# A change to a kernel

A Trainium2 kernel in raw Bass. Each change is traced through the code before it is run; then its result is given, and at the end why.

## The inputs

From the reference program:

~~~python
D_MODEL = 1024
BATCH = 1
SEQ = 512
DEPTH = 2
N_HEADS = 16
HEAD_DIM = 64
ATTN_WIDTH = N_HEADS * HEAD_DIM
DILATED_PATTERNS = ((128, 1), (512, 4), (2048, 16))
N_GROUPS = len(DILATED_PATTERNS)
FOX_Q_BLOCK = 128
ROT_DIM = HEAD_DIM // 4
ROPE_THETA = 500000.0
D_FF = -(-8 * D_MODEL // (3 * 256)) * 256
RMS_EPS = 1e-6
NEG_INF = -1e30
N_MIXERS = 2
N_A_LAYERS = (DEPTH + 1) // 2
N_B_LAYERS = DEPTH // 2
N_LRU = (DEPTH + 1) // 2
N_RET = DEPTH // 2
D_RNN = 3 * D_MODEL // 2
N_GATE_BLOCKS = 16
BLOCK_W = D_RNN // N_GATE_BLOCKS
CONV_W = 4
C_RG = 8.0
RET_HEADS = D_MODEL // 256
QK_HEAD = 256
V_HEAD = 2 * QK_HEAD
QK_DIM = RET_HEADS * QK_HEAD
V_DIM = RET_HEADS * V_HEAD
CHUNK = 128
ROPE_BASE = 10000.0
GN_EPS = 1e-5
_drawn_inputs = setup_inputs
def setup_inputs(seed=0):
    out = dict(first_inputs(seed))
    for name, value in second_inputs(seed + 1).items():
        if name != "x":
            out[name + "_2"] = value
    return out
def setup_inputs(seed=0):
    import zlib
    import numpy as np
    out = dict(_drawn_inputs(seed))
    spreads = {}
    factors = {'a_norm': 3.685, 'b_norm': 3.298, 'lru_b_a_2': 8.0, 'lru_b_x_2': 7.492}
    for name, (base, spread) in spreads.items():
        noise = np.random.default_rng([zlib.crc32(name.encode()), seed]).standard_normal(out[name].shape)
        drawn = base * np.exp(spread * noise) if base else spread * noise
        out[name] = __import__('jax').numpy.asarray(drawn.astype(out[name].dtype))
    for name, factor in factors.items():
        out[name] = (out[name] * factor).astype(out[name].dtype)
    return out
~~~

## The kernel

This version passes the check below. Parts that the changes do not touch are left out, as marked.

~~~python
from contextlib import ExitStack
import numpy as np
import concourse.bass as bass
from concourse import mybir
F32 = mybir.dt.float32
F32R = mybir.dt.float32r
ALU = mybir.AluOpType
ACT = mybir.ActivationFunctionType
AX = mybir.AxisListType
P = 128
T = 512
TB = T // P
D = 1024
DT = D // P
# ... lines 15 to 24 left out
PHASES = [("A", 72), ("AO", 8), ("F0", 44), ("D0", 22), ("BF", 1), ("B", 24), ("BO", 8), ("F1", 44),
          ("D1", 22), ("L", 24), ("LG", 8), ("LO", 12), ("R", 48), ("RO", 16)]
# ... lines 27 to 32 left out
VEC = {}
_n = 0
for _name, _count in [("a_norm", 8), ("ffn0", 8), ("b_norm", 8), ("ffn1", 8), ("final", 8), ("pre0", 8),
                      ("post0", 8), ("pre1", 8), ("conv0", LT), ("conv1", LT), ("conv2", LT), ("conv3", LT),
                      ("conv_b", LT), ("b_a", LT), ("b_x", LT), ("lam", LT), ("b_f", 1)]:
    VEC[_name] = _n
    _n += _count
NVEC = _n
# ... lines 41 to 45 left out
def program(nc, ws, x, vec, cst, sel, turn_a, turn_r, decay, post1, out):
    with ExitStack() as ctx:
        def sem(name):
            return ctx.enter_context(nc.semaphore(name))
# ... lines 50 to 57 left out
        R = sb("R", [P, DT, T])
        operand_at = top[0]
        XH = sb("XH", [P, DT, T], F32R)
        XL = sb("XL", [P, DT, T], F32R)
# ... lines 62 to 65 left out
        VC = sb("VC", [P, NVEC])
        GV = sb("GV", [P, 2, DT])
# ... lines 68 to 71 left out
        SQS = sb("SQS", [P, T])
# ... lines 73 to 93 left out
        A_O = a("A_O", [P, 4, 4, T])
# ... lines 95 to 113 left out
        XTOK = sb("XTOK", [P, TB, D], at=arena)
# ... lines 115 to 124 left out
        B_O = a("B_O", [P, DT, T])
# ... lines 126 to 155 left out
        L_O = sb("L_O", [P, DT, T], at=tmp)
# ... lines 157 to 171 left out
        R_ST = a("R_ST", [P, 64])
        base_qk = arena + 2 * 16 * T * 4
        OUT = sb("OUT", [P, TB, D], at=base_qk)
        GAIN = sb("GAIN", [P, D], at=base_qk + 16384)
        R_T = [sb("R_T1", [P, 2, T], at=base_qk + 16384), sb("R_T2", [P, 2, T], at=base_qk + 16384 + 4096)]
        PS = ctx.enter_context(nc.psum_tensor("PS", [P, 8, 512], F32))
        ident = CST[:, IDENT:IDENT + P]
        ones = CST[:, ONES:ONES + P]
        landed = [sem(f"landed{i}") for i in range(RING)]
# ... lines 181 to 189 stand in the diff
        sq_mul, sq_sum = sem("sq_mul"), sem("sq_sum")
        stat_done, rb_var, rb_std, rb_ready = sem("stat_done"), sem("rb_var"), sem("rb_std"), sem("rb_ready")
        tab_ready = sem("tab_ready")
        rot_a, rot_sh, rot_m, qk_ready, v_ready = (
            sem("rot_a"), sem("rot_sh"), sem("rot_m"), sem("qk_ready"), sem("v_ready"))
        s_done, max_done, nm_ready, p_ready = sem("s_done"), sem("max_done"), sem("nm_ready"), sem("p_ready")
        t_done, pt_copied, pv_done, o_copied = sem("t_done"), sem("pt_copied"), sem("pv_done"), sem("o_copied")
        st_turned, st_copied, st_step, st_exp, st_z = (
            sem("st_turned"), sem("st_copied"), sem("st_step"), sem("st_exp"), sem("st_z"))
        bc_done, bc_used, y_sum = sem("bc_done"), sem("bc_used"), sem("y_sum")
        g_ready, u_ready, sg_ready, gs_ready, ht_ready, hh_ready, hl_ready = (
            sem("g_ready"), sem("u_ready"), sem("sg_ready"), sem("gs_ready"), sem("ht_ready"), sem("hh_ready"),
            sem("hl_ready"))
        fz_done, lf_step, lf_exp, nc_ready, cb_done, cb_ready, dg_ready = (
            sem("fz_done"), sem("lf_step"), sem("lf_exp"), sem("nc_ready"), sem("cb_done"), sem("cb_ready"),
            sem("dg_ready"))
        bq_ready = sem("bq_ready")
        xr_ready, xc_ready, conv_step, ch_ready, cl_ready = (
            sem("xr_ready"), sem("xc_ready"), sem("conv_step"), sem("ch_ready"), sem("cl_ready"))
        lg_ready, lsg_ready, lgs_ready = sem("lg_ready"), sem("lsg_ready"), sem("lgs_ready")
        ls_step, ls_exp, ls_ready = sem("ls_step"), sem("ls_exp"), sem("ls_ready")
        sig_done, ae_done, q_done, sqrt_done, xs_done, ix_done, bt_done, h_done, y_done = (
            sem("sig_done"), sem("ae_done"), sem("q_done"), sem("sqrt_done"), sem("xs_done"), sem("ix_done"),
            sem("bt_done"), sem("h_done"), sem("y_done"))
        lo_copied, post_mul = sem("lo_copied"), sem("post_mul")
        rt_turned, rt_ready = sem("rt_turned"), sem("rt_ready")
        rr_step, rr_ready, rv_ready, rg_ready, rsg_ready, rgs_ready = (
            sem("rr_step"), sem("rr_ready"), sem("rv_ready"), sem("rg_ready"), sem("rsg_ready"), sem("rgs_ready"))
        rs_done, rpt_ready, ro_done, gn_step, gn_std, gn_ready, rn_ready, ry_ready, yt_done, yh_ready, yl_ready = (
            sem("rs_done"), sem("rpt_ready"), sem("ro_done"), sem("gn_step"), sem("gn_std"), sem("gn_ready"),
            sem("rn_ready"), sem("ry_ready"), sem("yt_done"), sem("yh_ready"), sem("yl_ready"))
        ss_done, fin_step, fin_std, o_scaled, o_ready, out_done = (
            sem("ss_done"), sem("fin_step"), sem("fin_std"), sem("o_scaled"), sem("o_ready"), sem("out_done"))
# ... lines 223 to 301 left out
        def stat(m, kind, h, blocks):
            half, g = A_BODIES[m]
            row = 4 * (3 * half + g)
            if isinstance(blocks, slice):
# ... lines 306 to 311 left out
        rr_bn, gn_r = sem("rr_bn"), sem("gn_r")
        e_done, st_hi, sel_ready = sem("e_done"), sem("st_hi"), sem("sel_ready")
        gv_ready, post_sq, fold_step = sem("gv_ready"), sem("post_sq"), sem("fold_step")
        front_done, front_used, v_half, r_part = sem("front_done"), sem("front_used"), sem("v_half"), sem("r_part")
        z_step = sem("z_step")
        spread_ready, ms_ready, mg_step, w_diff, w_exp, w_ready = (
            sem("spread_ready"), sem("ms_ready"), sem("mg_step"), sem("w_diff"), sem("w_exp"), sem("w_ready"))
# ... lines 319 to 331 left out
            if u < U["F0"]:
                hf, q = divmod(u - U["AO"], 4)
                return rows_of(U["AO"] + 4 * (q // 2) + 2 * hf, 256 * (q % 2))
            return [ws[u]]
        LANDED = []
        for u in range(UNITS):
            LANDED.append(16 * len(source(u)) + (LANDED[u - RING] if u >= RING else 0))
# ... lines 339 to 347 stand in the diff
                parts = source(u)
                for i, part in enumerate(parts):
                    slot = WR[:, u % RING, :]
                    if len(parts) == 2:
                        slot = slot[:, 512 * i:512 * i + 512].rearrange("p (k c) -> p k c", k=2)
                    sp.dma_start(slot, part).then_inc(landed[u % RING], 16)
            for tb in range(TB):
                sp.wait_ge(o_ready, 2 * tb + 2)
                sp.dma_start(out[tb * P:(tb + 1) * P, :], OUT[:, tb, :]).then_inc(out_done, 16)
            sp.wait_ge(out_done, 16 * TB)
        @block.tensor
        def _(pe):
            def unit(u, kpair, hi, lo, bank, first, last, stationary, ready=None):
                s = u % RING
                pe.wait_ge(lo_ready, u + 1)
                for kk in range(2):
# ... lines 364 to 366 left out
                    for o in range(4):
                        if stationary:
                            cols = slice(kk * T + o * P, kk * T + (o + 1) * P)
                            pairs = [(WH[:, s, cols], hi[:, k, :]), (WH[:, s, cols], lo[:, k, :]),
                                     (WL[:, s, cols], hi[:, k, :])]
                        else:
                            cols = slice(kk * T, (kk + 1) * T)
# ... lines 374 to 386 left out
            def statistics(s, bank, groups=()):
                pe.wait_ge(sq_sum, 7 * (s + 1) if s < 6 else 7 * s)
                mm = pe.matmul(PS[:, bank, :], ones, SQS[:, :], start=True, stop=True)
                for g in groups:
                    for b in range(TB):
                        mm = pe.matmul(PS[:, bank + 1, 4 * g + b:4 * g + b + 1], token_block(SQS[:, :], g, b),
                                       ones[:, 0:1], start=True, stop=True)
                mm.then_inc(stat_done, 1)
            def x_ready(v):
                def wait(k):
                    pe.wait_ge(x_hi, 8 * v + k + 1)
                    pe.wait_ge(x_lo, 8 * v + k + 1)
                return wait
            def attention(items, item0, own, values_ready, Q, K, V, PR, PT, forget):
                other = 4 - own
                N = len(items)
                for n in range(N + 3):
                    if n < N:
                        h, segs = items[n]
                        rows = slice(HD * (h % 2), HD * (h % 2) + HD)
# ... lines 407 to 427 left out
                    if 0 <= m < N:
                        h, segs = items[m]
                        rows = slice(HD * (h % 2), HD * (h % 2) + HD)
# ... lines 431 to 434 left out
                        if pair >= 2 and h % 2 == 0:
                            pe.wait_ge(o_copied, PAIR0[0] + pair - 1)
                        for qb, kbs, c in segs:
                            for j, kb in enumerate(kbs):
                                mm = pe.matmul(PS[rows, own + pair % 2, qb * P:(qb + 1) * P],
                                               V[:, kb, h * HD:(h + 1) * HD],
                                               PT[:, m % 2, c + j * P:c + (j + 1) * P],
# ... lines 442 to 454 stand in the diff
                pe.matmul(PS[:, bank + o, :], WH[:, s, cols], lo[:, k, :], start=False, stop=False)
                return pe.matmul(PS[:, bank + o, :], WL[:, s, cols], hi[:, k, :], start=False, stop=last)
            def pair_unit(u, k0, hi, lo, bank, first, last, ready=None):
                pe.wait_ge(lo_ready, u + 1)
                for kk in range(4):
                    if ready is not None:
                        ready(k0 + kk)
# ... lines 462 to 467 left out
            def value_unit(u, j, g, half, first, last):
                cols = WH[:, u % RING, :], WL[:, u % RING, :]
                for kk in range(2):
                    wh, wl = (c[:, kk * T:(kk + 1) * T] for c in cols)
                    for o in (2 * half, 2 * half + 1):
                        xh = token_block(XH[:, 2 * j + kk, :], g, o)
                        xl = token_block(XL[:, 2 * j + kk, :], g, o)
                        pe.matmul(PS[:, o, :], xh, wh, start=first and kk == 0, stop=False)
                        pe.matmul(PS[:, o, :], xh, wl, start=False, stop=False)
                        mm = pe.matmul(PS[:, o, :], xl, wh, start=False, stop=last and kk == 1)
                return mm
            def projected(m):
                u, g = U["A"] + 12 * m, A_BODIES[m][1]
                for n in range(4):
                    if n >= 2:
# ... lines 483 to 488 stand in the diff
                for j in range(4):
                    pe.wait_ge(lo_ready, u + 8 + j + 1)
                    if j == 0:
                        pe.wait_ge(rot_sh, 8 * m + 6)
                    mm = value_unit(u + 8 + j, j, g, 0, j == 0, j == 3)
                    if j == 3:
# ... lines 495 to 500 left out
            def attend(e):
# ... lines 502 to 504 left out
                if kind == "scores":
                    m, i, h, segs, _ = item_of(e)
                    rows = slice(HD * (h % 2), HD * (h % 2) + HD)
# ... lines 508 to 525 left out
                elif kind == "merge":
# ... lines 527 to 530 left out
                    rows, cols = slice(32 * g, 32 * g + 8), slice(t * P, (t + 1) * P)
# ... lines 532 to 541 left out
                if item_of(e - 3):
                    m, i, h, segs, n = item_of(e - 3)
                    rows = slice(HD * (h % 2), HD * (h % 2) + HD)
# ... lines 545 to 563 left out
            for q in range(4):
# ... lines 565 to 568 left out
                half_unit = pair_unit(U["AO"] + q, 0, XH, XL, FIRST_BANK[q % 2], True, True, x_ready(1))
# ... lines 570 to 575 left out
            for q in range(4):
                if q < 2:
                    pe.wait_ge(r_part, 6 + 2 * q)
                else:
                    pe.wait_ge(r_done, 8 + 2 * q - 2)
# ... lines 581 to 586 left out
            def swiglu(layer, v, s):
                f, dn = U[f"F{layer}"], U[f"D{layer}"]
                for j in range(11):
# ... lines 590 to 594 left out
                    group(f + 4 * j, 4, XH, XL, 4 if j % 2 == 0 else 0, ready=x_ready(v),
# ... lines 596 to 606 left out
            pe.wait_ge(r_done, 21)
            pe.wait_ge(lo_ready, u + 1)
            for k in range(DT):
                x_ready(3)(k)
                cols = slice(k * P, (k + 1) * P)
                pe.matmul(PS[:, 4, :], WH[:, u % RING, cols], XH[:, k, :], start=k == 0, stop=False)
                pe.matmul(PS[:, 4, :], WH[:, u % RING, cols], XL[:, k, :], start=False, stop=False)
                mm = pe.matmul(PS[:, 4, :], WL[:, u % RING, cols], XH[:, k, :], start=False, stop=k == DT - 1)
# ... lines 615 to 625 left out
            for half in range(2):
                u = U["B"] + 12 * half
                own, other = body_banks(half), 4 - body_banks(half)
                group(u, 4, XH, XL, own, between=None if half else {1: lambda: statistics(2, 6, (0,))})
# ... lines 630 to 634 left out
                group(u + 4, 4, XH, XL, other)
                pe.wait_ge(bq_ready, 8 * half + 4)
                group(u + 8, 4, XH, XL, own, stationary=False)
# ... lines 638 to 649 left out
            pe.wait_ge(sel_in, 16)
            for t in range(DT):
# ... lines 652 to 654 left out
            for d in range(2):
                if d:
                    pe.wait_ge(bc_used, 8)
                group(U["BO"] + 4 * d, 4, XH, XL, 4 * d, ready=x_ready(4))
            swiglu(1, 5, 3)
            def two_norms():
                pe.wait_ge(sq_sum, 42)
                pe.matmul(PS[:, 6, :], ones, SQS[:, :], start=True, stop=True).then_inc(stat_done, 1)
                pe.matmul(PS[:, 7, :], ones, L_X[:, 1, :], start=True, stop=True).then_inc(stat_done, 1)
            for j in range(3):
                if j:
                    pe.wait_ge(xr_ready, 4 * j)
                group(U["L"] + 8 * j, 4, XH, XL, 0, ready=x_ready(6),
# ... lines 668 to 671 left out
                group(U["L"] + 8 * j + 4, 4, XH, XL, 4)
            pe.wait_ge(xr_ready, 12)
            pe.wait_ge(lg_ready, 12)
            for j in range(4):
                pe.wait_ge(ch_ready, 3 * j + 3)
                pe.wait_ge(cl_ready, 3 * j + 3)
                for which in range(2):
# ... lines 679 to 683 left out
                    for o in range(3):
                        blocks = [(n, i) for n, (i, oo) in enumerate(GATE_BLOCKS) if oo == o]
                        for n, i in blocks:
                            cols = slice(n * P, (n + 1) * P)
# ... lines 688 to 697 left out
            def post_sums(a, b):
                pe.wait_ge(lo_copied, 1)
                for k in range(a, b):
                    pe.wait_ge(post_sq, k + 1)
                    mm = pe.matmul(PS[:, 0, :], ones, L_G[:, k, :], start=k == 0, stop=k == DT - 1)
# ... lines 703 to 714 left out
            for h in range(RH):
                u = U["R"] + 12 * h
                own, other = own_banks(h), 4 - own_banks(h)
                group(u, 4, XH, XL, own, ready=x_ready(7),
# ... lines 719 to 723 left out
                group(u + 4, 4, XH, XL, other, stationary=False)
                pe.wait_ge(rr_step, 4 * h + 4)
                group(u + 8, 4, XH, XL, own, stationary=False)
# ... lines 727 to 742 left out
            def residual_turned():
                pe.wait_ge(yl_ready, 16)
                pe.wait_ge(yh_ready, 16)
                for b in range(TB):
                    if b >= 2:
                        pe.wait_ge(rt_ready, b - 1)
                    for k in range(DT):
                        mm = pe.transpose(PS[:, 4 + 2 * (b % 2) + k // 4, (k % 4) * P:(k % 4 + 1) * P],
                                          R[:, k, b * P:(b + 1) * P], ident)
# ... lines 752 to 760 left out
        def _(act):
            halved = [0]
            def split(end):
                for u in range(halved[0], min(end, UNITS)):
                    s = u % RING
                    act.wait_ge(landed[s], LANDED[u])
                    nc.scalar.activation(WH[:, s, :], WR[:, s, :], ACT.Copy).then_inc(hi_ready, 1)
                halved[0] = max(halved[0], end)
            def build_x(v, version, gain, before, ks=range(DT)):
                for k in ks:
                    act.wait_ge(r_done, 8 * version + k + 1)
                    if k == ks[0]:
                        act.wait_ge(unit_used, before)
                    nc.scalar.activation(XH[:, k, :], R[:, k, :], ACT.Copy,
                                         scale=VC[:, VEC[gain] + k:VEC[gain] + k + 1]).then_inc(x_hi, 1)
# ... lines 776 to 784 stand in the diff
                    act.wait_ge(nm_ready, n + 1)
                    for qb, kbs, c in segs:
                        w = slice(c, c + P * len(kbs))
                        x = nc.scalar.activation(A_P[:, n % 3, w], A_P[:, n % 3, w], ACT.Exp, bias=stat(m, 0, h, qb),
                                                 accum_out=stat(m, 1, h, qb))
                    x.then_inc(p_ready, 1)
                elif ENTRIES[e][0] == "weights":
                    act.wait_ge(w_diff, 2 * ENTRIES[e][1] + 2)
                    nc.scalar.activation(A_W, A_W, ACT.Exp).then_inc(w_exp, 1)
                elif ENTRIES[e][0] == "turn":
                    act.wait_ge(front_done, FRONT[e] + 1)
                    nc.scalar.activation(A_WH[0:96, :], PS[0:96, S_BANK + FRONT[e] % 2, :], ACT.Copy).then_inc(st_hi, 1)
                elif ENTRIES[e][0] == "merge":
                    _, half, t, j = ENTRIES[e]
# ... lines 799 to 807 stand in the diff
                    split(u + i // 2 + 4)
                    if m == 0 and i == 7:
                        root(0, T + 12)
                    if m == 1 and i == 0:
                        for g in range(3):
                            rows = slice(32 * g, 32 * g + 8)
                            nc.scalar.activation(A_SR[rows, :].rearrange("p (h j) -> p h j", h=8),
                                                 CST[rows, IDENT + 32 * g:IDENT + 32 * g + 8].unsqueeze(2)
                                                 .to_broadcast([8, 8, HD]), ACT.Copy).then_inc(sel_ready, 1)
                    for e in SPOT.get((m, i), ()):
                        attend(e)
                    if i >= 22:
# ... lines 820 to 826 left out
                        for b in (2 * i - 44, 2 * i - 43):
                            nc.scalar.activation(A_V[:, b, :], PS[:, b, :], ACT.Copy, scale=rstd_col(A_BODIES[m][1], b))\
# ... lines 829 to 832 left out
            for k in range(4):
                nc.scalar.activation(XH[:, k, :], A_Y[:, k, :], ACT.Copy).then_inc(x_hi, 1)
# ... lines 835 to 840 left out
            for q in range(4):
                split(ao + 4 + q + 4)
                build_x(2, 1, "ffn0", ao + 4, (2 * q, 2 * q + 1))
            def swiglu(layer, s):
# ... lines 845 to 847 left out
                for j in range(11):
# ... lines 849 to 855 left out
                    nc.scalar.activation(HH[:, 2 * j:2 * j + 2, :], F_U[:, :, :], ACT.Copy).then_inc(hh_ready, 1)
# ... lines 857 to 859 left out
            build_x(3, 2, "b_norm", d0, range(0, 4))
            split(d0 + 26)
            build_x(3, 2, "b_norm", d0, range(4, 8))
            split(U["BF"] + 7)
            root(2, T + 4)
            act.dma_start(B_SEL[:, :], sel).then_inc(sel_in, 16)
            split(U["BF"] + 9)
            act.wait_ge(lf_step, 3)
            nc.scalar.activation(B_E[:, :], B_A[:, :], ACT.Exp, scale=-1.0).then_inc(lf_exp, 1)
            def gate_copied(half, h):
# ... lines 870 to 873 left out
                nc.scalar.activation(B_CB[:, hh % 2, :], PS[:, body_banks(half) + 2 + h % 2, :], ACT.Copy)\
                    .then_inc(cb_ready, 1)
            for half in range(2):
# ... lines 877 to 882 left out
                for b in range(TB):
                    nc.scalar.activation(B_V[:, b, :], PS[:, body_banks(half) + b, :], ACT.Copy, scale=rstd_col(0, b))\
                        .then_inc(v_ready, 1)
                item0 = ITEM0[6 + half]
                for n, (h, segs) in enumerate(FORGET_ITEMS):
# ... lines 888 to 891 left out
                    w = slice(0, P * len(kbs))
# ... lines 893 to 897 left out
            for t in range(DT):
                act.wait_ge(bc_used, t + 1)
                nc.scalar.activation(XH[:, t, :], B_Q[:, t % 2, :], ACT.Copy).then_inc(x_hi, 1)
            split(U["BO"] + 8)
            split(U["F1"] + 4)
            build_x(5, 3, "ffn1", U["F1"])
# ... lines 904 to 906 left out
            for k in range(DT):
                act.wait_ge(r_done, 32 + k + 1)
                if k == 0:
                    act.wait_ge(unit_used, U["F1"] + 44)
                nc.scalar.activation(XH[:, k, :], R[:, k, :], ACT.Copy, scale=GV[:, 1, k:k + 1]).then_inc(x_hi, 1)
# ... lines 912 to 916 left out
            nc.scalar.activation(L_S[:, 1, :], L_S[:, 0, :], ACT.Exp, scale=-1.0).then_inc(ls_exp, 1)
            for j in range(3):
# ... lines 919 to 921 left out
                for o in range(4):
# ... lines 923 to 926 left out
                    nc.scalar.activation(L_XC[:, c % 2, :], L_XR[:, c % 2, 3:T + 3], ACT.Identity,
                                         scale=VC[:, VEC["conv3"] + c:VEC["conv3"] + c + 1],
                                         bias=VC[:, VEC["conv_b"] + c:VEC["conv_b"] + c + 1]).then_inc(xc_ready, 1)
                    act.wait_ge(conv_step, 3 * c + 3)
                    nc.scalar.activation(CH[:, c, :], L_XC[:, c % 2, :], ACT.Copy).then_inc(ch_ready, 1)
# ... lines 932 to 939 left out
            for j in range(5):
                i = j % 2
                if j < 4:
# ... lines 943 to 948 left out
                    for which, (dst, bias) in enumerate(((L_R2[i], "b_a"), (L_I2[i], "b_x"))):
                        act.wait_ge(unit_used, u + which + 1)
                        for o in range(3):
                            c = VEC[bias] + 3 * j + o
                            nc.scalar.activation(dst[:, o, :], PS[:, 4 * which + o, :], ACT.Sigmoid,
                                                 bias=VC[:, c:c + 1]).then_inc(sig_done, 1)
# ... lines 955 to 958 left out
                if j < 4:
# ... lines 960 to 962 left out
                    for o in range(3):
                        c = 3 * j + o
                        nc.scalar.activation(L_A2[i][:, o, :], L_R2[i][:, o, :], ACT.Exp, scale=L_S[:, 5, c:c + 1])\
                            .then_inc(ae_done, 1)
                    act.wait_ge(ae_done, 6 * j + 3)
                    for o in range(3):
                        c = 3 * j + o
                        nc.scalar.activation(L_R2[i][:, o, :], L_R2[i][:, o, :], ACT.Tanh, scale=L_S[:, 7, c:c + 1])\
# ... lines 971 to 973 left out
                if j:
                    act.wait_ge(y_done, j)
                    for o in range(3):
                        nc.scalar.activation(CH[:, 3 * (j - 1) + o, :], L_A2[1 - i][:, o, :], ACT.Copy)\
                            .then_inc(ch_ready, 1)
            split(U["LO"] + 10)
            for d in range(2):
# ... lines 981 to 983 left out
                for k in range(4 * d, 4 * d + 4):
                    nc.scalar.activation(L_G[:, k, :], PS[:, k, :], ACT.Square).then_inc(post_sq, 1)
                split(U["LO"] + 16) if d == 0 else None
            root(6)
            build_x(7, 6, "pre1", U["R"])
            act.wait_ge(post_mul, 8)
            act.dma_start(R_COS[:, :], turn_r[0]).then_inc(rotr_in, 16)
            act.dma_start(R_SIN[:, :], turn_r[1]).then_inc(rotr_in, 16)
            def outputs_high(h):
                for j in range(4):
                    act.wait_ge(yt_done, 4 * h + j + 1)
                    nc.scalar.activation(YH[:, 4 * h + j, :], PS[:, own_banks(h) + j, :], ACT.Copy)\
                        .then_inc(yh_ready, 1)
            for h in range(RH):
                u = U["R"] + 12 * h
# ... lines 999 to 1001 left out
                else:
                    act.wait_ge(r_done, 56)
                act.dma_start(R_D[:, :], decay[h]).then_inc(decay_in, 16)
# ... lines 1005 to 1013 left out
                for b in range(TB):
                    nc.scalar.activation(R_G[:, b, :], PS[:, other + b, :], ACT.Copy, scale=rstd_col(0, b))\
# ... lines 1016 to 1018 left out
                    nc.scalar.activation(R_SG[:, b % 2, :], PS[:, other + b, :], ACT.Sigmoid,
                                         scale=rstd_col(0, b)).then_inc(rsg_ready, 1)
# ... lines 1021 to 1024 left out
                for b in range(TB):
                    nc.scalar.activation(R_V[:, b, :], PS[:, own + b, :], ACT.Copy, scale=rstd_col(0, b))\
# ... lines 1027 to 1032 left out
                for b in range(TB):
                    if 4 * h + b >= 2:
                        act.wait_ge(ry_ready, 4 * h + b - 1)
                    nc.scalar.activation(R_SG[:, b % 2, :], PS[:, own + b, :], ACT.Identity,
                                         scale=R_ST[:, 12 + b:13 + b], bias=R_ST[:, 16 + b:17 + b])\
# ... lines 1038 to 1041 left out
            act.dma_start(GAIN[:, :], post1.partition_broadcast(P)).then_inc(gain_in, 16)
            split(U["RO"] + 12)
            for d in range(2):
                act.wait_ge(unit_used, U["RO"] + 8 * (d + 1))
                for b in range(TB):
                    if 4 * d + b:
                        act.wait_ge(ss_done, 4 * d + b)
                    nc.scalar.activation(R_PT[:, 0:T], PS[:, 4 * d + b, :], ACT.Square,
# ... lines 1050 to 1054 left out
        def _(pool):
            def squares(s, src, ready, i=None):
                i = s if i is None else i
                for k in range(DT):
                    ready(k)
                    if k == 0:
                        if s:
                            pool.wait_ge(stat_done, s)
                        nc.gpsimd.tensor_tensor(SQS[:, :], src[:, 0, :], src[:, 0, :], ALU.mult).then_inc(sq_mul, 1)
                        continue
                    if 7 * i + k - 1:
                        pool.wait_ge(sq_sum, 7 * i + k - 1)
                    nc.gpsimd.tensor_tensor(SQT[:, :], src[:, k, :], src[:, k, :], ALU.mult).then_inc(sq_mul, 1)
                    pool.wait_ge(sq_mul, 8 * i + k + 1)
# ... lines 1069 to 1075 stand in the diff
                body = 3 * half + j
                pool.wait_ge(front_used, FRONT[e] + 1)
                if j == 1:
                    if half and t == 0:
                        pool.wait_ge(x_lo, 8 + 4)
                    nc.gpsimd.tensor_tensor(A_Y[:, t, :], A_O[:, (body - 1) % 4, t, :], A_O[:, body % 4, t, :], ALU.add)\
                        .then_inc(y_sum, 1)
                if j == 2:
                    pool.wait_ge(y_sum, 8 * half + 2 * t + 1)
                    nc.gpsimd.tensor_tensor(A_Y[:, t, :], A_Y[:, t, :], A_O[:, body % 4, t, :], ALU.add)\
                        .then_inc(y_sum, 1)
            def rotate(m, n):
# ... lines 1088 to 1093 left out
                nc.gpsimd.tensor_tensor(by_step(dst, g), steps_of(A_T1[:, r % 2, :], g), steps_of(A_SH[:, r % 2, :], g),
                                        ALU.add).then_inc(qk_ready, 1)
# ... lines 1096 to 1105 left out
            def swiglu(layer, s, version):
                squares(s, R, residual(version))
# ... lines 1108 to 1113 left out
            squares(2, R, residual(2))
# ... lines 1115 to 1117 left out
            for k in range(DT):
                pool.wait_ge(r_done, 32 + k + 1)
                first, n, m = SQS if k == 0 else SQT, 32 + 2 * k, 28 + 2 * k - 2
                second = L_X[:, 1, :] if k == 0 else L_X[:, 2, :]
                if k == 1:
                    pool.wait_ge(sq_mul, 34)
                if k >= 2:
                    pool.wait_ge(sq_sum, m)
                nc.gpsimd.tensor_tensor(first[:, :], R[:, k, :], R[:, k, :], ALU.mult).then_inc(sq_mul, 1)
                pool.wait_ge(sq_mul, n + 1)
                nc.gpsimd.tensor_tensor(second, first[:, :], GV[:, 0, k:k + 1].to_broadcast([P, T]), ALU.mult)\
                    .then_inc(sq_mul, 1)
                if k:
                    nc.gpsimd.tensor_tensor(SQS[:, :], SQS[:, :], SQT[:, :], ALU.add).then_inc(sq_sum, 1)
                    pool.wait_ge(sq_mul, n + 2)
                    nc.gpsimd.tensor_tensor(L_X[:, 1, :], L_X[:, 1, :], L_X[:, 2, :], ALU.add).then_inc(sq_sum, 1)
# ... lines 1134 to 1138 left out
            for j in range(4):
# ... lines 1140 to 1143 left out
                tiles, i = slice(3 * j, 3 * j + 3), j % 2
                nc.gpsimd.tensor_tensor(L_X[:, :, :], CH[:, tiles, :].bitcast(F32), CL[:, tiles, :].bitcast(F32),
                                        ALU.add).then_inc(xs_done, 1)
# ... lines 1147 to 1151 left out
            squares(7, R, residual(6), 6)
            for h in range(RH):
                for j in range(4):
# ... lines 1155 to 1158 left out
                    nc.gpsimd.tensor_tensor(R_QK[:, j, :], R_T[0][:, i, :], R_T[1][:, 1 - i, :],
                                            ALU.subtract if i == 0 else ALU.add).then_inc(rr_ready, 1)
        @block.vector
        def _(dve):
            tt, stt, ts = nc.vector.tensor_tensor, nc.vector.scalar_tensor_tensor, nc.vector.tensor_scalar
            lowered = [0]
            def split(end):
                for u in range(lowered[0], min(end, UNITS)):
                    s = u % RING
                    dve.wait_ge(hi_ready, u + 1)
                    tt(WL[:, s, :], WR[:, s, :], WH[:, s, :].bitcast(F32), ALU.subtract).then_inc(lo_ready, 1)
                lowered[0] = max(lowered[0], end)
            def x_low(v, gain, k):
                dve.wait_ge(x_hi, 8 * v + k + 1)
                dve.wait_ge(r_done, 8 * VERSION[v] + k + 1)
                stt(XL[:, k, :], R[:, k, :], VC[:, VEC[gain] + k:VEC[gain] + k + 1], XH[:, k, :].bitcast(F32),
                    ALU.mult, ALU.subtract).then_inc(x_lo, 1)
            VERSION = {0: 0, 2: 1, 3: 2, 5: 3, 6: 5, 7: 6}
            def r_inc(ins):
                ins.then_inc(r_done, 1)
            def variance(s, bank, width=T):
                dve.wait_ge(stat_done, s + 1)
                v = PS[:, bank:bank + 2, :].rearrange("p b t -> p (b t)")
                ts(RB[:, 0:width], v[:, 0:width], 1.0 / D, RMS_EPS, ALU.mult, ALU.add).then_inc(rb_var, 1)
# ... lines 1183 to 1186 left out
            def add_out(v, gain, end, unit_step, late=False):
                for d in range(2):
# ... lines 1189 to 1193 left out
                    for k in range(4 * d, 4 * d + 4):
                        r_inc(tt(R[:, k, :], R[:, k, :], PS[:, k, :], ALU.add))
                        if gain and k % 4 and not late:
                            x_low(v, gain, k - 1)
                    if gain and not late:
                        x_low(v, gain, 4 * d + 3)
                for k in range(DT if gain and late else 0):
                    x_low(v, gain, k)
            def attention_tail(items, n, item0, bank, PT, copy_out):
# ... lines 1203 to 1206 left out
                        dve.wait_ge(pv_done, item0 + m - 1)
                    w = width(items[m][1])
                    nc.vector.tensor_copy(PT[:, m % 2, 0:w], PS[:, bank + 2 + m % 2, 0:w]).then_inc(pt_copied, 1)
                m = n - 3
                if 0 <= m < len(items):
                    h = items[m][0]
# ... lines 1213 to 1229 stand in the diff
                    if g == 0:
                        return CST[:, BAND + P * (2 - len(kbs)):BAND + 2 * P]
                    return CST[:, BAND + P:BAND + 2 * P] if g == 1 else CST[:, CLASS:CLASS + P]
                return of
            def own_stats(half):
                row = 12 * half
# ... lines 1236 to 1238 left out
            def weigh(half):
# ... lines 1240 to 1248 left out
                tt(A_W[:, 0], A_M[:, :, :], nm0, ALU.subtract).then_inc(w_diff, 1)
                tt(A_W[:, 1:3], A_M[:, :, :].unsqueeze(1).to_broadcast([P, 2, TB, 8]), nm12, ALU.subtract)\
# ... lines 1251 to 1255 left out
                tt(A_M[:, :, :], A_DZ[:, 0, :, :], A_DZ[:, 1, :, :], ALU.add).then_inc(z_step, 1)
                dve.wait_ge(z_step, 4 * half + 3)
                tt(A_M[:, :, :], A_M[:, :, :], A_DZ[:, 2, :, :], ALU.add).then_inc(z_step, 1)
# ... lines 1259 to 1263 left out
            def y_low(t):
                dve.wait_ge(x_hi, 8 + 4 + t + 1)
                tt(A_YL[:, t, :], A_Y[:, t, :], A_YH[:, t, :].bitcast(F32), ALU.subtract).then_inc(x_lo, 1)
            def attend(e):
                kind, bank = ENTRIES[e][0], S_BANK + FRONT[e] % 2
                if kind == "scores":
# ... lines 1270 to 1272 left out
                    for qb, kbs, c in segs:
                        w = slice(c, c + P * len(kbs))
                        x = nc.vector.tensor_tensor_reduce(A_P[:, n % 3, w], PS[:, bank, w], mask(kbs), HD ** -0.5,
                                                           3 * MASKED, ALU.add, ALU.max, A_MX[:, n % 2, qb:qb + 1])
                    x.then_inc(front_used, 1)
                    dve.wait_ge(front_used, FRONT[e] + 1)
                    blocks = slice(segs[0][0], segs[-1][0] + 1)
# ... lines 1280 to 1294 left out
                elif kind == "turn":
                    dve.wait_ge(st_hi, ENTRIES[e][1] + 1)
                    tt(A_WL[0:96, :], PS[0:96, bank, :], A_WH[0:96, :].bitcast(F32), ALU.subtract)\
                        .then_inc(front_used, 1)
                elif kind == "merge":
# ... lines 1300 to 1302 left out
                    tt(A_O[:, slot, t, :], A_O[:, slot, t, :], PS[:, bank, :], ALU.mult).then_inc(front_used, 1)
# ... lines 1304 to 1312 left out
                if item_of(e - 3):
                    m, i, h, segs, n = item_of(e - 3)
                    if last_of_pair(m, i):
# ... lines 1316 to 1319 left out
                        nc.vector.tensor_copy(by_class(A_O[:, m % 4, h // 2, :], g), classes_of(PS[:, O_BANK, :], g))\
# ... lines 1321 to 1329 left out
            for m in range(6):
                u = U["A"] + 12 * m
                for i in range(24):
                    split(u + i // 2 + 4)
                    if m == 0 and i == 7:
                        variance(0, T_BANK, T + 12)
                        rstd(0, T + 12)
                        dve.wait_ge(rota_in, 32)
# ... lines 1338 to 1356 left out
            for k in range(4):
                dve.wait_ge(x_hi, 8 + k + 1)
                tt(XL[:, k, :], A_Y[:, k, :], XH[:, k, :].bitcast(F32), ALU.subtract).then_inc(x_lo, 1)
            for i in range(8):
# ... lines 1361 to 1363 left out
                if i % 2:
                    q = i // 2
                    dve.wait_ge(unit_used, ao + q + 1)
                    for d in range(2):
                        tt(R[:, 2 * q + d, :], R[:, 2 * q + d, :], PS[:, FIRST_BANK[q % 2] + d, :], ALU.add)\
# ... lines 1369 to 1372 left out
            for q in range(4):
# ... lines 1374 to 1376 left out
                for d in range(2):
                    r_inc(tt(R[:, 2 * q + d, :], R[:, 2 * q + d, :], PS[:, FIRST_BANK[q % 2] + d, :], ALU.add))
                if q:
                    x_low(2, "ffn0", 2 * q - 2)
                    x_low(2, "ffn0", 2 * q - 1)
            x_low(2, "ffn0", 6)
            x_low(2, "ffn0", 7)
            def swiglu(layer, s):
# ... lines 1385 to 1389 left out
                def low(j):
                    dve.wait_ge(hh_ready, 11 * layer + j + 1)
                    tt(HL[:, 2 * j:2 * j + 2, :], F_U[:, :, :], HH[:, 2 * j:2 * j + 2, :].bitcast(F32),
                       ALU.subtract).then_inc(hl_ready, 1)
# ... lines 1394 to 1424 left out
            step(ts(B_Z[:, :], B_Z[:, :], VC[0:NH, VEC["b_f"]:VEC["b_f"] + 1], None, ALU.add))
            step(stt(B_A[:, :], B_Z[:, :], -1.0, B_Z[:, :], ALU.mult, ALU.max))
            dve.wait_ge(lf_exp, 1)
            def log1p_half(e, s, w, q, stp):
                stp(ts(w, e, 2.0, None, ALU.add))
# ... lines 1430 to 1433 left out
                for odd in (15, 13, 11, 9, 7, 5, 3):
                    stp(stt(q, q, 1.0 / odd, w, ALU.add, ALU.mult))
                stp(stt(q, q, 1.0, s, ALU.add, ALU.mult))
            log1p_half(B_E[:, :], B_S[:, :], B_W[:, :], B_A[:, :], step)
            step(ts(B_Z[:, :], B_Z[:, :], 0.0, None, ALU.min))
            step(stt(B_A[:, :], B_A[:, :], 2.0, B_Z[:, :], ALU.mult, ALU.subtract))
            step(ts(B_A[:, :], B_A[:, :], 8.0, None, ALU.mult))
            step(nc.vector.memset(B_1[:, :], 1.0))
            nc.vector.tensor_tensor_scan(B_NC[:, :], B_1[:, :], B_A[:, :], 0.0, ALU.mult, ALU.add)\
                .then_inc(nc_ready, 1)
            def masked_gate(hh):
                dve.wait_ge(cb_ready, hh + 1)
                tt(B_DG[:, hh % 2, :].rearrange("p (b t) -> p b t", b=TB),
                   B_CB[:, hh % 2, :].rearrange("p (b t) -> p b t", b=TB),
                   CST[:, BAND + P:BAND + 2 * P].unsqueeze(1).to_broadcast([P, TB, P]), ALU.add).then_inc(dg_ready, 1)
            for half in range(2):
# ... lines 1450 to 1464 left out
                for n in range(len(FORGET_ITEMS) + 4):
                    if n < len(FORGET_ITEMS):
# ... lines 1467 to 1474 left out
                        diag = slice(qb * P, (qb + 1) * P)
                        ttr = nc.vector.tensor_tensor_reduce
                        if qb:
                            w = slice(0, qb * P)
                            ttr(B_P[:, n % 3, w], PS[:, other + n % 2, w], B_CB[:, hh % 2, w], HD ** -0.5, 3 * MASKED,
                                ALU.add, ALU.max, B_MX[:, hh, qb, 1:2])
                        ttr(B_P[:, n % 3, diag], PS[:, other + n % 2, diag], B_DG[:, hh % 2, diag], HD ** -0.5, 3 * MASKED,
                            ALU.add, ALU.max, B_MX[:, hh, qb, 0:1]).then_inc(max_done, 1)
# ... lines 1483 to 1496 left out
            for t in range(DT):
                dve.wait_ge(bc_done, t + 1)
                if t >= 2:
                    dve.wait_ge(x_lo, 8 * 4 + t - 1)
                tt(B_Q[:, t % 2, :], B_O[:, t, :], PS[:, 4 + t % 4, :], ALU.mult).then_inc(bc_used, 1)
                dve.wait_ge(x_hi, 8 * 4 + t + 1)
                tt(XL[:, t, :], B_Q[:, t % 2, :], XH[:, t, :].bitcast(F32), ALU.subtract).then_inc(x_lo, 1)
# ... lines 1504 to 1512 left out
            lam = VC[:, VEC["lam"]:VEC["lam"] + LT]
            nc.vector.memset(L_XR[:, :, 0:3], 0.0).then_inc(ls_ready, 1)
            dve.wait_ge(ls_ready, 1)
            for k in range(DT):
                dve.wait_ge(x_hi, 48 + k + 1)
                stt(XL[:, k, :], R[:, k, :], GV[:, 1, k:k + 1], XH[:, k, :].bitcast(F32), ALU.mult, ALU.subtract)\
                    .then_inc(x_lo, 1)
            lstep(stt(L_S[:, 0, :], lam, -1.0, lam, ALU.mult, ALU.max))
            split(U["L"] + 8)
            dve.wait_ge(stat_done, 6)
            ts(L_X[:, 0, :], PS[:, 6, :], 1.0 / D, RMS_EPS, ALU.mult, ALU.add).then_inc(rb_var, 1)
# ... lines 1524 to 1526 left out
            stt(RB[:, 0:T], L_X[:, 0, :], RMS_EPS, RB[:, 0:T], ALU.mult, ALU.add).then_inc(rb_var, 1)
            rstd(4)
            def after_first_inputs():
# ... lines 1530 to 1532 left out
                for k in range(DT):
                    c = VEC["final"] + k
                    r_inc(stt(R[:, k, :], R[:, k, :], VC[:, c:c + 1], L_X[:, 0, :], ALU.mult, ALU.mult))
                dve.wait_ge(ls_exp, 1)
                softplus()
            def softplus():
                log1p_half(L_S[:, 1, :], L_S[:, 2, :], L_S[:, 3, :], L_S[:, 4, :], lstep)
                lstep(ts(L_S[:, 2, :], lam, 0.0, None, ALU.min))
                lstep(stt(L_S[:, 3, :], L_S[:, 4, :], 2.0, L_S[:, 2, :], ALU.mult, ALU.subtract))
# ... lines 1542 to 1544 left out
            def convolve(c):
                for i in range(3):
# ... lines 1547 to 1550 left out
                    stt(L_XC[:, c % 2, :], L_XR[:, c % 2, i:i + T], VC[:, w:w + 1], L_XC[:, c % 2, :],
                        ALU.mult, ALU.add).then_inc(conv_step, 1)
            def conv_low(c):
                dve.wait_ge(ch_ready, c + 1)
                tt(CL[:, c, :], L_XC[:, c % 2, :], CH[:, c, :].bitcast(F32), ALU.subtract).then_inc(cl_ready, 1)
# ... lines 1556 to 1574 left out
            for j in range(5):
# ... lines 1576 to 1578 left out
                if j:
# ... lines 1580 to 1583 left out
                    for o in range(3):
                        nc.vector.tensor_tensor_scan(L_R2[1 - i][:, o, :], L_A2[1 - i][:, o, :], L_I2[1 - i][:, o, :],
                                                     0.0, ALU.mult, ALU.add).then_inc(h_done, 1)
# ... lines 1587 to 1596 left out
                if j < 4:
                    dve.wait_ge(ae_done, 6 * j + 6)
                    dve.wait_ge(e_done, j + 1)
                    stt(L_E2[i], L_E2[i], 1.0, L_R2[i], ALU.add, ALU.mult).then_inc(q_done, 1)
# ... lines 1601 to 1610 left out
            for k in range(DT):
                c = VEC["post0"] + k
                stt(L_O[:, k, :], L_O[:, k, :], VC[:, c:c + 1], RB[:, 0:T], ALU.mult, ALU.mult).then_inc(post_mul, 1)
# ... lines 1614 to 1621 left out
            dve.wait_ge(rotr_in, 32)
# ... lines 1623 to 1627 left out
            def outputs_low(h):
                for j in range(4):
                    dve.wait_ge(yt_done, 4 * h + j + 1)
                    dve.wait_ge(yh_ready, 4 * h + j + 1)
                    tt(YL[:, 4 * h + j, :], PS[:, own_banks(h) + j, :], YH[:, 4 * h + j, :].bitcast(F32),
                       ALU.subtract).then_inc(yl_ready, 1)
            for h in range(RH):
# ... lines 1635 to 1655 left out
                dve.wait_ge(decay_in, 16 * (h + 1))
# ... lines 1657 to 1670 left out
                ts(R_ST[:, 8:12], st[:, :, 1], GN_EPS, None, ALU.add).then_inc(gn_step, 1)
# ... lines 1672 to 1674 left out
                stt(R_ST[:, 16:20], st[:, :, 0], -1.0, R_ST[:, 12:16], ALU.mult, ALU.mult).then_inc(gn_ready, 1)
# ... lines 1676 to 1689 left out
            dve.wait_ge(gain_in, 16)
# ... lines 1691 to 1697 left out
            tt(R_ST[:, 8:12], R_ST[:, 0:4], R_ST[:, 4:8], ALU.add).then_inc(fin_step, 1)
            dve.wait_ge(fin_step, 1)
            ts(R_ST[:, 8:12], R_ST[:, 8:12], 1.0 / D, RMS_EPS, ALU.mult, ALU.add).then_inc(fin_step, 1)
# ... lines 1701 to 1704 left out
            for b in range(TB):
                for d in range(2):
                    w = slice(T * d, T * d + T)
                    stt(OUT[:, b, w], R[:, 4 * d + b, :], R_ST[:, 12 + b:13 + b], OUT[:, b, w],
                        ALU.mult, ALU.add).then_inc(o_ready, 1)
# ... lines 1710 to 1738 left out
def kernel(**inputs):
# ... lines 1740 to 1771 left out
    vec = np.zeros((P, NVEC), f32)
# ... lines 1773 to 1795 left out
~~~

## The check

Each version is built for the chip and then run in the instruction-level simulator with its race detector on. The run must end, and the outputs must be finite and agree with the reference within bounds. A version can fail by a data race, a semaphore race, a deadlock, NaN or inf, wrong values, a read of memory that it has not written, or a refusal by the build. The simulator fills memory that was never written with NaN and refuses most reads of bytes that still belong to an earlier tile.

## Change 1, to the kernel above

~~~diff
--- before.py
+++ after.py
@@ -181,9 +181,10 @@
         hi_ready = sem("hi_ready")
         lo_ready = sem("lo_ready")
         unit_used = sem("unit_used")
-        consts_in, x_in, rota_in, rotr_in, gain_in, decay_in, sel_in = (
-            sem("consts_in"), sem("x_in"), sem("rota_in"), sem("rotr_in"), sem("gain_in"), sem("decay_in"),
+        consts_in, vec_in, rota_in, rotr_in, gain_in, decay_in, sel_in = (
+            sem("consts_in"), sem("vec_in"), sem("rota_in"), sem("rotr_in"), sem("gain_in"), sem("decay_in"),
             sem("sel_in"))
+        x_half = [sem(f"x_half{i}") for i in range(2)]
         x_turned = sem("x_turned")
         r_done = sem("r_done")
         x_hi, x_lo = sem("x_hi"), sem("x_lo")
@@ -339,9 +340,11 @@
         block = ctx.enter_context(nc.Block())
         @block.sync
         def _(sp):
-            sp.dma_start(XTOK[:, :, :], x.rearrange("(b p) d -> p b d", p=P)).then_inc(x_in, 16)
             sp.dma_start(CST[:, :], cst).then_inc(consts_in, 16)
-            sp.dma_start(VC[:, :], vec).then_inc(consts_in, 16)
+            for i in range(2):
+                columns = slice(T * i, T * i + T)
+                sp.dma_start(XTOK[:, :, columns], x.rearrange("(b p) d -> p b d", p=P)[:, :, columns])\
+                    .then_inc(x_half[i], 16)
             for u in range(UNITS):
                 if u >= RING:
                     sp.wait_ge(unit_used, u - RING + 1)
@@ -442,13 +445,15 @@
                                                start=j == 0, stop=j == len(kbs) - 1)
                         mm.then_inc(pv_done, 1)
             PAIR0 = [0]
-            pe.wait_ge(x_in, 16)
-            pe.wait_ge(consts_in, 32)
+            pe.wait_ge(consts_in, 16)
             for k in range(DT):
+                if k % 4 == 0:
+                    pe.wait_ge(x_half[k // 4], 16)
                 for b in range(TB):
                     mm = pe.transpose(PS[:, k, b * P:(b + 1) * P], XTOK[:, b, k * P:(k + 1) * P], ident)
                 mm.then_inc(x_turned, 1)
-            pe.wait_ge(r_done, 8)
+            pe.wait_ge(r_done, 2)
+            pe.wait_ge(x_lo, 2)
             def weight_rows(s, kk, o, hi, lo, k, bank, first, last):
                 cols = slice(256 * kk + o * P, 256 * kk + (o + 1) * P)
                 pe.matmul(PS[:, bank + o, :], WH[:, s, cols], hi[:, k, :], start=first, stop=False)
@@ -483,6 +488,9 @@
                         pe.wait_ge(rot_sh, 8 * m + 2 * n - 2)
                     elif m:
                         pe.wait_ge(v_ready, 4 * m - 2 + 2 * n)
+                    else:
+                        pe.wait_ge(r_done, 2 * n + 2)
+                        pe.wait_ge(x_lo, 2 * n + 2)
                     for j in range(2):
                         yield from pair_unit(u + 2 * n + j, 4 * j, XH, XL, FIRST_BANK[n % 2], j == 0, j == 1,
                                              None if m or n else x_ready(0))
@@ -776,9 +784,10 @@
             def root(s, width=T):
                 act.wait_ge(rb_var, s + 1)
                 nc.scalar.activation(RB[:, 0:width], RB[:, 0:width], ACT.Sqrt).then_inc(rb_std, 1)
+            act.dma_start(VC[:, :], vec).then_inc(vec_in, 16)
             act.dma_start(A_COS[:, :], turn_a[0]).then_inc(rota_in, 16)
             act.dma_start(A_SIN[:, :], turn_a[1]).then_inc(rota_in, 16)
-            act.wait_ge(consts_in, 32)
+            act.wait_ge(vec_in, 16)
             def attend(e):
                 if item_of(e):
                     m, i, h, segs, n = item_of(e)
@@ -799,9 +808,16 @@
                     if half and j == 2:
                         act.wait_ge(y_sum, 8 + 2 * t + 2)
                         nc.scalar.activation(A_YH[:, t, :], A_Y[:, t, :], ACT.Copy).then_inc(x_hi, 1)
-            for u in range(4):
-                split(u + 1)
-                build_x(0, 0, "a_norm", 0, range(2 * u, 2 * u + 2))
+            for d in range(2):
+                for k in range(4 * d, 4 * d + 4):
+                    act.wait_ge(x_turned, k + 1)
+                    nc.scalar.activation(XH[:, k, :], PS[:, k, :], ACT.Copy,
+                                         scale=VC[:, VEC["a_norm"] + k:VEC["a_norm"] + k + 1]).then_inc(x_hi, 1)
+                split(d + 1)
+            split(3)
+            for k in range(DT):
+                act.wait_ge(r_done, k + 1)
+                nc.scalar.activation(A_O[:, k // 4, k % 4, :], R[:, k, :], ACT.Square).then_inc(sq_mul, 1)
             for m in range(6):
                 u = U["A"] + 12 * m
                 for i in range(24):
@@ -1069,7 +1085,12 @@
                     nc.gpsimd.tensor_tensor(SQS[:, :], SQS[:, :], SQT[:, :], ALU.add).then_inc(sq_sum, 1)
             def residual(version):
                 return lambda k: pool.wait_ge(r_done, 8 * version + k + 1)
-            squares(0, R, residual(0))
+            for k in range(1, DT):
+                pool.wait_ge(sq_mul, k + 1)
+                if k > 1:
+                    pool.wait_ge(sq_sum, k - 1)
+                so_far = A_O[:, 0, 0, :] if k == 1 else SQS[:, :]
+                nc.gpsimd.tensor_tensor(SQS[:, :], so_far, A_O[:, k // 4, k % 4, :], ALU.add).then_inc(sq_sum, 1)
             pool.wait_ge(tab_ready, 2)
             def merge(e):
                 _, half, t, j = ENTRIES[e]
@@ -1213,17 +1234,19 @@
                     if h % 2 and (m == len(items) - 1 or items[m + 1][0] != h):
                         dve.wait_ge(pv_done, item0 + m + 1)
                         copy_out(h // 2)
-            dve.wait_ge(consts_in, 32)
+            dve.wait_ge(vec_in, 16)
             final, pre0 = VC[:, VEC["final"]:VEC["final"] + DT], VC[:, VEC["pre0"]:VEC["pre0"] + DT]
             tt(GV[:, 0, :], final, final, ALU.mult).then_inc(gv_ready, 1)
             tt(GV[:, 1, :], final, pre0, ALU.mult).then_inc(gv_ready, 1)
-            for k in range(DT):
-                dve.wait_ge(x_turned, k + 1)
-                r_inc(nc.vector.tensor_copy(R[:, k, :], PS[:, k, :]))
-            for u in range(4):
-                split(u + 1)
-                x_low(0, "a_norm", 2 * u)
-                x_low(0, "a_norm", 2 * u + 1)
+            for d in range(2):
+                for k in range(4 * d, 4 * d + 4):
+                    dve.wait_ge(x_turned, k + 1)
+                    r_inc(nc.vector.tensor_copy(R[:, k, :], PS[:, k, :]))
+                    dve.wait_ge(x_hi, k + 1)
+                    c = VEC["a_norm"] + k
+                    stt(XL[:, k, :], PS[:, k, :], VC[:, c:c + 1], XH[:, k, :].bitcast(F32), ALU.mult, ALU.subtract)\
+                        .then_inc(x_lo, 1)
+                split(d + 1)
             swap = list(range(8, 16)) + list(range(8)) + list(range(16, 32))
             def masks(g):
                 def of(kbs):
~~~

### Trace

1. Hunks in order.
- Semaphores: `x_in` is replaced by `vec_in`; `x_half[0]` and `x_half[1]` are added, two more in total.
- SP: `CST` loads first on `consts_in`; the `VC` load leaves SP; `XTOK` loads as two column halves on `x_half[i]`.
- PE start: waits `consts_in` 16 and `x_half[k // 4]`; after the transposes it waits `r_done` 2 and `x_lo` 2 in place of `r_done` 8.
- PE `projected`: for m = 0, n < 2, it waits `r_done` and `x_lo` at `2 * n + 2`.
- ACT: issues the `VC` DMA on `vec_in` and waits `vec_in` 16 in place of `consts_in` 32.
- ACT: `XH[:, k, :]` is built from `PS[:, k, :]` after `x_turned`; squares of `R` go into `A_O` on `sq_mul`.
- Pool: `squares(0, ...)` is replaced by seven adds from `A_O` into `SQS` on `sq_sum`.
- DVE: waits `vec_in`; the copy of `PS[:, k, :]` into `R` is followed by `XL` built from `PS[:, k, :]`; `split(1)` and `split(2)`.

2. Loads. Half i covers columns 512i to 512i+511. Transposes k = 0..3 read columns 0..511 after `x_half[0]` 16, and k = 4..7 read 512..1023 after `x_half[1]` 16. `consts_in`, `vec_in` and each `x_half` now carry one DMA each, so 16 is the full count and no two transfers can fill one wait. `ident` is covered by `pe.wait_ge(consts_in, 16)`. `VC` is covered on ACT and DVE by `vec_in` 16.

3. PSUM bank k, producer. PE writes four transposes into `PS[:, k, ...]` and the last one carries `then_inc(x_turned, 1)`. `x_turned` reaches k+1 once bank k is whole: 1 for bank 0, 4 for bank 3, 8 for bank 7.

4. PSUM bank k, readers before the change. Only DVE read it, in `tensor_copy(R[:, k, :], PS[:, k, :])`. ACT's `build_x` and DVE's `x_low` both read `R` in SBUF, and `build_x` waited on `r_done`. That wait goes with the removed call.

5. PSUM bank k, readers after the change. There are three.
- ACT: `act.wait_ge(x_turned, k + 1)`, then `activation(XH[:, k, :], PS[:, k, :], ACT.Copy, ...)`.
- DVE: `dve.wait_ge(x_turned, k + 1)`, then `tensor_copy(R[:, k, :], PS[:, k, :])`.
- DVE: `dve.wait_ge(x_hi, k + 1)`, then `stt(XL[:, k, :], PS[:, k, :], ...)`.

Is ACT's read ordered with each DVE read? The `stt` follows `x_hi` k+1, which the ACT read itself increments on completion, so that pair is ordered. The `tensor_copy` stands before that wait.

6. The copy against the ACT read, by hand.
- k = 0: ACT's printed waits are `vec_in` 16 and `x_turned` 1. DVE's are `vec_in` 16 and `x_turned` 1. Both are released by the same increment and both read all 128 partitions and 512 columns of bank 0.
- k = 1: DVE has passed `x_hi` 1, which speaks of bank 0 only. ACT waits `x_turned` 2 and nothing from DVE. Bank 1 is again open to both.
- k = 4: ACT has run `split(1)`, which waits on `landed`. DVE has run `split(1)`, which waits `hi_ready` 1, an increment that precedes ACT's read of bank 4. No order follows.
- k = 7: DVE has seen `x_hi` 7, bank 6. ACT first waits on `r_done` only in the Square loop, after all eight reads.

The loop bodies are printed whole, and neither holds a wait that orders the pair. The Trainium skill, page "PSUM — Partial Sum Buffer", states that two different engines on one bank and quadrant at once raise `PSUM_COLLISION`, a ScalarE read against a VectorE read included, and that colliding readers mostly get wrong data. The pair is an unordered bank conflict on every k, first at bank 0.

7. PE's reuse of the banks. The first group now starts after `r_done` 2 and `x_lo` 2. `x_lo` k+1 comes from the last DVE reader of bank k, which follows `x_hi` k+1, so banks 0 and 1 are free of both readers. Trip n = 1 waits 4 and 4, which frees banks 2 and 3. In trip n = 0, `x_ready(0)` waits `x_hi` and `x_lo` up to k+1 = 8 across k0 = 0 and 4, so all eight banks are drained before that trip ends. `FIRST_BANK` is defined in lines left out. If its first entry is 0, the waits cover the first writes; the printed lines show no fault here.

8. Deadlock. PE transposes need only DMAs. ACT for d = 0 needs `x_turned` 1..4, then `landed`. DVE needs `x_turned`, `x_hi` and `hi_ready` 1, all issued on ACT ahead of any wait on DVE. ACT's Square loop waits `r_done` 1..8, and DVE reaches `r_done` 8 needing only `x_hi` 7 and `hi_ready` 1. DVE's `split(2)` needs `hi_ready` 2, issued before the Square loop. Units 2 and 3 are halved by `split(u + i // 2 + 4)` at m = 0, i = 0 on both engines, on ACT after the squares. No cycle forms.

9. Counts for the squares. The old `squares(0, ...)` gave 8 on `sq_mul` and 7 on `sq_sum`. ACT now gives 8 on `sq_mul` and Pool 7 on `sq_sum`, so `pe.wait_ge(sq_sum, 7 * (s + 1))` at s = 0 still means 7. Trip k = 1 waits `sq_mul` 2 and adds `A_O[:, 0, 0, :]` and `A_O[:, 0, 1, :]`. Trip k = 2 waits `sq_mul` 3 and `sq_sum` 1, which covers its read of `SQS`. Trip k = 7 waits 8 and 6 and reads `A_O[:, 1, 3, :]`, inside `[P, 4, 4, T]`. Pool's own later `sq_mul` increments come after its wait for 8, so the first eight values have a single producer.

10. `A_O` as scratch. Each slice is written under that name by a Square before Pool reads it. The Square for k follows `r_done` k+1, hence `x_turned` k+1. `XTOK` lies at `arena`, and the offset of `A_O` is set in lines left out. All eight ACT reads wait up to `x_turned` 8 before the first Square, so every transpose of `XTOK` has completed whatever the overlap. The later DVE write of attention output into `A_O` depends on `rstd(0)`, which follows `stat_done` 1 and `sq_sum` 7; the waits in between are left out.

11. Legality. The `stt` has one PSUM tensor input and one SBUF tensor input, with an SBUF pointer scalar; the same skill page allows VectorE one tensor input from PSUM. ScalarE may read PSUM. Pool's new operands, `A_O` and `SQS`, are in SBUF. The values are unchanged, since `R` is an fp32 copy of the same bank. `x_hi`, `x_lo` and `r_done` each still gain 8.

12. ACT dropped `consts_in`. Its later `CST` read for `A_SR` follows `x_turned`, which follows PE's wait on `consts_in` 16. DVE's mask reads are covered by the same chain.

13. Weighing. Loads, counts, operand rules and progress close on printed lines. One fault stands: ACT's read of `PS[:, k, :]` and DVE's `tensor_copy` from the same bank are released by the same `x_turned` value with nothing between them. The missing order holds on every schedule and is met at bank 0, right after the first four transposes. The forecast is a data race reported as a PSUM bank conflict. The remaining doubt is whether the detector flags two reads.

Verdict before the run: it fails with a data race (chance of passing: 17 in 100).

### Result

The version failed with a data race.

~~~text
PsumBankConflict: PSUM bank conflict (core 0): Activation READ(PS) and the earlier DVE READ(PS) both use PSUM bank 0, partitions 0-31, and nothing orders them: the earlier instruction is DVE instruction #3 and engine Activation is only synchronized with DVE instructions through #0.
Prior Instruction I-15416 : DVE TensorCopy wait:S[x_turned]>=1 out=[dt.float32@R_49_set:[[4096, 128], [1, 512]]] in=[dt.float32@PS_set:[[4096, 128], [1, 512]]]  update:S[r_done]++1
Current Instruction I-12854 : ACT Activation wait:S[x_turned]>=1 out=[dt.float32r@XH_50_set:[[4096, 128], [1, 512]]] in=[dt.float32@PS_set:[[4096, 128], [1, 512]], 0, dt.float32@VC_55_set:[[161, 128], [1, 1]], 0] func=ActivationFunctionType.Copy  update:S[x_hi]++1
~~~

## Trying a fix

Steps 5 and 6 found it: bank 0's earlier reader, DVE #3, is `tensor_copy` into `R`; the current one is ACT's `XH` read; both wait only `x_turned` 1. Waiting `x_hi` k+1 before the copy orders every bank, and the `stt` needs that wait anyway.

~~~diff
--- before.py
+++ after.py
@@ -1242,6 +1242,6 @@
                 for k in range(4 * d, 4 * d + 4):
                     dve.wait_ge(x_turned, k + 1)
+                    dve.wait_ge(x_hi, k + 1)
                     r_inc(nc.vector.tensor_copy(R[:, k, :], PS[:, k, :]))
-                    dve.wait_ge(x_hi, k + 1)
                     c = VEC["a_norm"] + k
                     stt(XL[:, k, :], PS[:, k, :], VC[:, c:c + 1], XH[:, k, :].bitcast(F32), ALU.mult, ALU.subtract)\
~~~

Both DVE reads of bank k now follow ACT's read, for all eight k. No count changes. ACT reaches `x_hi` 8 needing only `x_turned` and `landed`, and waits on `r_done` only afterwards, so no cycle forms. The remaining risk is a second fault behind the first: `FIRST_BANK`, whose values are left out, and the scratch use of `A_O`, whose neighbours are left out. PE's printed waits likely cover the banks. Chance of passing: 85 in 100.

The patched version passed the check.

The run confirms that ordering DVE's copy behind ACT's read closes the conflict (the patched version was not run on a chip). It is a cure: the two reads of one bank can no longer overlap. DVE's `x_turned` wait is now redundant. With DVE's waits left as change 1 had them, a wait for `r_done` k+1 before ACT's read of bank k would also order them; on top of this patch it would deadlock. "needing only `x_turned` and `landed`" is false: `act.wait_ge(vec_in, 16)` comes first. The remarks on `FIRST_BANK` and `A_O` rest on left-out lines, and the forecast said so.

## Why change 1 failed

The rule comes from the Trainium skill, page "PSUM — Partial Sum Buffer": two engines on one bank and quadrant at once raise `PSUM_COLLISION`, a ScalarE read against a VectorE read included. Before the change, `build_x` read `R` after `r_done`, so ACT stayed off these banks.

A chip would be harmed where the reads overlap: status 1004 and mostly wrong read data, by that page (not run).

The trace in hindsight. The forecast of the trace was right. Steps 5 and 6 decided it: they separated the ordered `stt` from the unordered `tensor_copy` and placed the first conflict at bank 0. Step 8 is false on ACT: "Units 2 and 3 are halved by `split(u + i // 2 + 4)`"; ACT's `split(3)` halves unit 2 before the Square loop, and only unit 3 is left for that call. Step 8 also counts `x_turned` among the increments "all issued on ACT"; PE issues it, from the transposes. Its "needing only `x_hi` 7 and `hi_ready` 1" leaves out `x_turned` 8 and `vec_in` 16, which DVE also waits for before `r_done` 8. The finding of no cycle stands, and the patched version ran to its end. The first run settles the doubt in step 13: the detector flags two reads. Steps 7 and 10 rested on left-out lines (`FIRST_BANK`, the offset of `A_O`, the waits before DVE's write into `A_O`) and said so. The patched version showed no second fault.

To carry over. When a change moves an engine's read from an SBUF copy to the PSUM bank itself, list every access to that bank and quadrant, reads and writes alike, and find what orders each pair from different engines. Two readers waiting on the same producer count are not ordered with each other by that wait.
